# A change to a kernel

A Trainium2 kernel in raw Bass. Each change is traced through the code before it is run; then its result is given, and at the end why.

## The inputs

From the reference program:

~~~python
D_MODEL = 1024
BATCH = 1
SEQ = 256
DEPTH = 2
N_MIXERS = 4
ALPHA = (2.0 * DEPTH) ** 0.25
BETA = (8.0 * DEPTH) ** -0.25
LN_EPS = 1e-5
NEG_INF = -1e30
TINY = 1e-30
ROPE_THETA = 10000.0
MLSTM_HEADS = 8
MLSTM_QK_DIM = D_MODEL // MLSTM_HEADS // 2
MLSTM_V_DIM = D_MODEL // MLSTM_HEADS
MLSTM_CONV = 4
MLSTM_CHUNK = 64
NSA_HEADS = 16
NSA_KV_HEADS = 4
NSA_HEAD_DIM = D_MODEL // NSA_HEADS
CMP_STRIDE = 16
CMP_BLK = 2 * CMP_STRIDE
SEL_BLK = 64
N_SEL = 16
NSA_WINDOW = 512
NSA_QB = 32
FORCE_SCORE = 1e4
DIL_HEADS = 16
DIL_HEAD_DIM = D_MODEL // DIL_HEADS
DIL_GROUPS = ((128, 1), (512, 4), (2048, 16))
POOL_WINDOWS = (2, 4, 8, 16)
POOL_GROUP = D_MODEL // len(POOL_WINDOWS)
N_EXPERTS = 64
TOP_K = 8
N_EXPERT_GROUPS = 8
TOPK_GROUPS = 4
EXPERT_FF = 256
SHARED_FF = 256
ROUTED_SCALE = 2.5
ROW_BLK = 128
PLE_DIM = 256
kernel_name = "hybrid_mlstm_nsa_dilated_pool_moe"
~~~

The reference program's inputs, by name, type and shape:

~~~text
x: float32 [1, 256, 1024]
p: float32 [2, 1, 256, 256]
ln_g: float32 [2, 2, 1024]
ln_b: float32 [2, 2, 1024]
mlstm_w_in: float32 [1, 1024, 3088]
mlstm_conv: float32 [1, 4, 1024]
mlstm_ig_bias: float32 [1, 8]
mlstm_fg_bias: float32 [1, 8]
mlstm_norm_g: float32 [1, 1024]
mlstm_w_out: float32 [1, 1024, 1024]
nsa_w_in: float32 [1, 1024, 2608]
nsa_cmp_pos_k: float32 [1, 32, 64]
nsa_cmp_pos_v: float32 [1, 32, 64]
nsa_cmp_wk: float32 [1, 32, 64, 64]
nsa_cmp_wv: float32 [1, 32, 64, 64]
nsa_w_out: float32 [1, 1024, 1024]
dil_w_in: float32 [0, 1024, 7168]
dil_w_out: float32 [0, 1024, 1024]
pool_w: float32 [0, 4, 256, 256]
pool_scale: float32 [0, 1024]
router_w: float32 [2, 1024, 64]
router_bias: float32 [2, 64]
exp_w_gate: float32 [2, 64, 1024, 256]
exp_w_up: float32 [2, 64, 1024, 256]
exp_w_down: float32 [2, 64, 256, 1024]
sh_w_gate: float32 [2, 1024, 256]
sh_w_up: float32 [2, 1024, 256]
sh_w_down: float32 [2, 256, 1024]
ple_w: float32 [2, 256, 1024]
ple_gate_w: float32 [2, 1024, 1024]
~~~

## The kernel

This version passes the check below. Parts that the changes do not touch are left out, as marked.

~~~python
from contextlib import ExitStack
import numpy as np
# ... lines 3 to 8 stand in the diff
P = 128
D = 1024
T = 256
NT = T // P
KD = D // P
DEPTH = 2
# ... lines 15 to 17 left out
MH, MDK, MDV, MCONV = 8, 64, 128, 4
NH, NG, NDH = 16, 4, 64
NJ = NH // NG
CSTR, CBLK = 16, 32
NCMP = T // CSTR - 1
NE, TOPK, NEG, TOPG, FF = 64, 8, 8, 4, 256
SCALE_R = 2.5
PLE = 256
# ... lines 26 to 34 stand in the diff
    heads = [("S", 0)]
    for h in range(MH):
        heads += ([("S", h + 1)] if h + 1 < MH else []) + [("num", h)]
# ... lines 38 to 40 left out
def nsa_groups():
    units = []
    for u in range(NUNIT + 1):
        units += ([("US", u)] if u < NUNIT else []) + ([("UT", u - 1)] if u else [])
    return ([("x1T", g) for g in range(4)] + ["g", "pos"]
            + ["q0", "q1", "rq0", "q2", "rq1", "q3", "rq2", "kc", "rq3", "vc", "ks", "vs", "rks", "kw", "vw", "rkw"]
# ... lines 47 to 53 stand in the diff
for _layer, _mixer in enumerate((mlstm_groups(), nsa_groups())):
    _before, _after = tail_groups(_layer)
    for _g in [(_layer, g) for g in _mixer] + _before:
# ... lines 57 to 60 left out
    for _g in _after:
# ... lines 62 to 64 left out
LOOP_PIECES = 3 * EPB
PIECE_LOOP, PIECE_MIX, PIECE_OUT, PIECE_SH, PIECE_PLE = [], [], [], [], []
_n = 0
for _layer in range(DEPTH):
# ... lines 69 to 75 left out
    _n += LOOP_PIECES * N_BODIES
    PIECE_PLE.append(_n)
    _n += 5
# ... lines 79 to 85 stand in the diff
for _layer in range(DEPTH):
    _names = ([("qk", g) for g in range(4)] + [("v", g) for g in range(4)] + [("o", g) for g in range(4)] if _layer == 0
              else ["q0", "q1", "q2", "q3", "kc", "vc", "ks", "vs", "kw", "vw"])
    for _j, _g in enumerate(_names):
        USED[PIECE_MIX[_layer] + _j] = ("bank", AT[(_layer, _g)])
    for _j in range(4):
        _rows += 1
        USED[PIECE_OUT[_layer] + _j] = ("rows", _rows)
    USED[PIECE_SH[_layer]] = ("bank", AT[(_layer, "sh_gate")])
    USED[PIECE_SH[_layer] + 1] = ("bank", AT[(_layer, "sh_up")])
    _rows += 1
    USED[PIECE_SH[_layer] + 2] = ("rows", _rows)
# ... lines 98 to 108 stand in the diff
    USED[PIECE_PLE[_layer] + 4] = ("bank", AT[(_layer, ("pg", 3))])
CONST_COLS = {}
def constants():
    parts = []
    def add(name, a):
        a = np.asarray(a, np.float32).reshape(P, -1)
        at = sum(x.shape[1] for x in parts)
        CONST_COLS[name] = (at, at + a.shape[1])
        parts.append(a)
    idx = np.arange(P)
# ... lines 119 to 133 left out
    half = NDH // 2
# ... lines 135 to 143 left out
    add("cos_c", cos)
    add("sin_c", sin)
    t = idx[:, None, None] + P * np.arange(NT)[None, :, None]
# ... lines 147 to 152 stand in the diff
class Chain:
    def __init__(self, eng, semaphore):
        self.eng, self.sem, self.n = eng, semaphore, {}
    def step(self, ins, semaphore=None):
        s = semaphore or self.sem
        self.n[str(s)] = n = self.n.get(str(s), 0) + 1
        ins.then_inc(s, 1)
        self.eng.wait_ge(s, n)
# ... lines 161 to 168 stand in the diff
                sems[name] = ctx.enter_context(nc.semaphore(name))
            return sems[name]
        ring = sb("ring", [P, RING, SLOT])
        x = sb("x", [P, NT, D])
        xT = sb("xT", [P, KD, T])
        z = sb("z", [P, NT, D])
        bufA = sb("bufA", [P, 2048])
        bufB = sb("bufB", [P, NT * MH * (MDV + 1)])
        bufC = sb("bufC", [P, 2048])
        bufD = sb("bufD", [P, 2048])
# ... lines 179 to 182 left out
        silu = sb("silu", [P, 2, 512])
        hid = sb("hid", [P, 2, 512])
        cw_b = sb("cw_b", [P, EPB, T])
# ... lines 186 to 196 stand in the diff
        rank = sb("rank", [P, NT * NEG])
        gcmp = sb("gcmp", [P, NT, NEG, NEG])
        geq = sb("geq", [P, NT, NEG, NEG])
        rsum = sb("rsum", [P, NT])
        lnst = sb("lnst", [P, NT, 2, 6])
        lnmv = sb("lnmv", [P, NT, 2])
# ... lines 203 to 209 stand in the diff
        hst = sb("hst", [P, 6])
        pos_in = sb("pos_in", [CBLK, 2, P])
# ... lines 212 to 216 left out
        cst16 = sb("cst16", [P, NT, NH])
        nden = sb("nden", [P, NT, NH])
# ... lines 219 to 225 stand in the diff
        ident = cst("ident")
        landed = [sem(f"landed{s}") for s in range(RING)]
# ... lines 228 to 234 stand in the diff
            eng.wait_ge(bank_full[AT[g] % NB_WORK], AT[g] // NB_WORK + 1)
            return work[AT[g] % NB_WORK]
        def free(ins, g):
            return ins.then_inc(bank_free[AT[g] % NB_WORK], 1)
        def wait_free(pe, g):
            if AT[g] >= NB_WORK:
                pe.wait_ge(bank_free[AT[g] % NB_WORK], AT[g] // NB_WORK)
            return work[AT[g] % NB_WORK]
        def wait_read(eng, g):
            eng.wait_ge(bank_free[AT[g] % NB_WORK], AT[g] // NB_WORK + 1)
        qk = bufA[:].rearrange("p (c t) -> p c t", c=8)
        v_aug = bufB[:].rearrange("p (t h e) -> p t h e", t=NT, h=MH)
# ... lines 247 to 252 stand in the diff
        hid_flat = hid[:].rearrange("p b c -> p (b c)")
        def decay(h):
# ... lines 255 to 274 left out
        u_p = [silu_flat[:, 0:384], silu_flat[:, 384:768]]
        u_pT = [bufD[:, 0:384], bufD[:, 384:768]]
# ... lines 277 to 282 stand in the diff
            def col(w, lo):
                return w.rearrange("(p k) n -> p k n", k=KD)[:, :, lo:lo + 256]
            def row(w, j, k=KD):
                return w.rearrange("(p k) n -> p k n", k=k)[:, 2 * j:2 * j + 2, :]
            def wait_slot(n, i=0):
                if n >= RING:
                    how, at = USED[n - RING]
                    if how == "rows":
                        sp.wait_ge(rows_used, i * EPB + at)
                    else:
                        sp.wait_ge(bank_full[at % NB_WORK], i * (LOOP_GROUPS // NB_WORK) + (at // NB_WORK + 1))
            def load(n, src):
                wait_slot(n)
                dst = ring[:, n % RING, :].rearrange("p (k n) -> p k n", k=src.shape[1])
                sp.dma_start(dst, src).then_inc(landed[n % RING], 16)
            for layer in range(DEPTH):
                w_in = a["mlstm_w_in" if layer == 0 else "nsa_w_in"][0]
                w_out = a["mlstm_w_out" if layer == 0 else "nsa_w_out"][0]
                n0 = PIECE_MIX[layer]
                for j in range(PIECES_MIX[layer]):
                    if layer == 1 and j < 4:
                        wait_slot(n0 + j)
                        dst = ring[:, (n0 + j) % RING, :].rearrange("p (k c g n) -> p k c g n", k=KD, c=2, g=2)
                        for c in range(2):
                            for par in range(2):
                                lo = ((2 * (j // 2) + par) * NJ + (j % 2) * 2 + c) * NDH
                                src = w_in.rearrange("(p k) n -> p k n", k=KD)[:, :, lo:lo + NDH]
                                sp.dma_start(dst[:, :, c, par, :], src).then_inc(landed[(n0 + j) % RING], 16)
# ... lines 311 to 317 left out
                n0 = PIECE_LOOP[layer]
                exp_w = {k: a[n][layer] for k, n in (("g", "exp_w_gate"), ("u", "exp_w_up"), ("d", "exp_w_down"))}
                for j, (kind, e) in enumerate(BODY):
                    wait_slot(n0 + j)
                    src = exp_w[kind][e].rearrange("(p k) n -> p (k n)", p=P)
                    sp.dma_start(ring[:, (n0 + j) % RING, :], src).then_inc(landed[(n0 + j) % RING], 16)
                with sp.Fori(0, N_BODIES - 1) as i:
                    for j, (kind, e) in enumerate(BODY):
# ... lines 326 to 335 stand in the diff
        @block.gpsimd
        def _(pool):
# ... lines 338 to 345 left out
            pool.dma_start(ln_p[:, 0, :], a["mlstm_norm_g"][0].partition_broadcast(P)).then_inc(sem("ld_norm"), 16)
            for layer in range(DEPTH):
                if layer:
                    pool.wait_ge(sem("cw_ready"), layer)
                pool.dma_start(router[:], a["router_w"][layer].rearrange("(p k) n -> p k n", k=KD)).then_inc(sem("ld_router"), 16)
                pool.dma_start(rbias[:], a["router_bias"][layer].partition_broadcast(P)).then_inc(sem("ld_router"), 16)
                if layer == 1:
# ... lines 353 to 358 left out
                    for i, n in enumerate(("nsa_cmp_wk", "nsa_cmp_wv")):
                        for par in range(2):
                            dst = cmp_w[i][par * NDH:(par + 1) * NDH]
                            pool.dma_start(dst, a[n][0].rearrange("l d e -> d l e")).then_inc(sem("ld_cmpw"), 16)
                for k in range(2):
                    if layer or k:
                        pool.wait_ge(sem("ln_done"), 2 * layer + k)
                    else:
                        pool.wait_ge(sem("norm_g_used"), 1)
                    pool.dma_start(ln_p[:, 0, :], a["ln_g"][layer, k].partition_broadcast(P)).then_inc(sem("ld_ln"), 16)
                    pool.dma_start(ln_p[:, 1, :], a["ln_b"][layer, k].partition_broadcast(P)).then_inc(sem("ld_ln"), 16)
                    if k == 0:
# ... lines 371 to 386 stand in the diff
            def transposes(layer, name, src):
                for g in range(4):
# ... lines 389 to 394 left out
            def piece(n):
                pe.wait_ge(landed[n % RING], landed_value(n))
# ... lines 397 to 412 left out
            def rows_to_acc(srcT, n, j, first, last_piece):
# ... lines 414 to 419 left out
                return last.then_inc(rows_used, 1)
# ... lines 421 to 600 left out
            def tail(layer):
                pe.wait_ge(sem("ln_done"), 2 * layer + 1)
                transposes(layer, "xT", x[:])
                for g in range(4):
                    wait_read(pe, (layer, ("xT", g)))
                pe.wait_ge(sem("ld_router"), 32 * (layer + 1))
                ps = wait_free(pe, (layer, "logits"))
# ... lines 608 to 614 left out
                wait_read(pe, (layer, "sh_up"))
                pe.wait_ge(sem("acc_read"), 2 * layer + 1)
# ... lines 617 to 651 stand in the diff
                ps = wait_free(pe, (layer, "pT"))
                for k in range(2):
# ... lines 654 to 663 left out
                banks = [wait_free(pe, (layer, ("pg", q))) for q in range(4)]
                for j in range(4):
                    w = piece(n + 1 + j).rearrange("p (k c) -> p k c", k=2)
                    for i in range(2):
                        for q in range(4):
                            t, half = q // 2, q % 2
# ... lines 670 to 673 left out
                    if j < 3:
                        last.then_inc(rows_used, 1)
# ... lines 676 to 680 left out
        def _(act):
            af = nc.scalar.activation
            chain = Chain(act, sem("act_step"))
            def mlstm():
                act.wait_ge(sem("gabs"), 1)
                chain.step(af(gbuf[:, 2, :], gbuf[:, 2, :], ACT.Exp, scale=-1.0))
                af(gbuf[:, 2, :], gbuf[:, 2, :], ACT.Ln, bias=1.0).then_inc(sem("glog"), 1)
                act.wait_ge(sem("gneg"), 1)
                af(gbuf[:, 6, :], gbuf[:, 6, :], ACT.Exp).then_inc(sem("grows"), 1)
# ... lines 690 to 696 left out
                for g in range(4):
                    ps = wait_full(act, (0, ("v", g)))
                    src = ps[:, :].rearrange("p (t h e) -> p t h e", t=NT, h=2)
# ... lines 700 to 702 left out
                for g in range(4):
                    ps = wait_full(act, (0, ("o", g)))
                    src = ps[:, :].rearrange("p (t c) -> p t c", t=NT)
# ... lines 706 to 708 left out
            def norm(n):
                act.wait_ge(sem("ln_var"), n)
                af(lnmv[:, :, 1], lnmv[:, :, 1], ACT.Sqrt).then_inc(sem("ln_std"), 1)
            def nsa():
# ... lines 713 to 724 left out
                af(cs_s[:, :, :, 0:NCMP], cs_s[:, :, :, 0:NCMP], ACT.Exp, scale=NDH ** -0.5).then_inc(sem("cs_exp"), 1)
# ... lines 726 to 733 left out
                for u in range(NUNIT):
# ... lines 735 to 745 left out
                       accum_out=nden[:, 1, h:h + 1]).then_inc(sem("u_exp"), 1)
                    if u:
# ... lines 748 to 765 stand in the diff
                    free(af(sig_o[:, q // 2, (q % 2) * 512:(q % 2 + 1) * 512], ps[:, :], ACT.Sigmoid), (layer, ("pg", q)))
            mlstm()
# ... lines 768 to 773 left out
        def _(dve):
            chain = Chain(dve, sem("dve_step"))
            step = chain.step
            copy, ts, tt, stt = nc.vector.tensor_copy, nc.vector.tensor_scalar, nc.vector.tensor_tensor, nc.vector.scalar_tensor_tensor
            def copies_T(layer, name, dst):
                for g in range(4):
                    ps = wait_full(dve, (layer, (name, g)))
# ... lines 781 to 786 stand in the diff
                ts(gbuf[:, 0, :], ps[0:MH, 0:T], gbias[:, 0:1], None, ALU.add)
                free(ts(gbuf[:, 1, :], ps[0:MH, T:2 * T], gbias[:, 1:2], None, ALU.add), (0, "gates"))
                wait_read(dve, (0, "gates"))
                stt(gbuf[:, 2, :], gbuf[:, 1, :], -1.0, gbuf[:, 1, :], ALU.mult, ALU.max).then_inc(sem("gabs"), 1)
# ... lines 791 to 796 left out
                ts(gbuf[:, 5, :], gbuf[:, 5, :], -1.0, None, ALU.mult).then_inc(sem("gneg"), 1)
# ... lines 798 to 800 left out
                for g in range(4):
                    ps = wait_full(dve, (0, ("qk", g)))
                    for c in range(2):
                        ch = 2 * g + c
                        y, src = qk[:, ch, :], ps[:, c * T:(c + 1) * T]
# ... lines 806 to 844 left out
                ts(hmv[:, :, :, 1], hmv[:, :, :, 1], EPS, None, ALU.add).then_inc(sem("hvar"), 1)
# ... lines 846 to 854 left out
                step(last, sem("norm_g_used"))
                for g in range(4):
# ... lines 857 to 865 stand in the diff
                for t in range(NT):
                    for half in range(2):
# ... lines 868 to 872 left out
                ts(lnmv[:, :, 1], lnmv[:, :, 1], EPS, None, ALU.add).then_inc(sem("ln_var"), 1)
# ... lines 874 to 882 left out
                step(last, sem("ln_done"))
            def choose(layer):
                wait_read(dve, (layer, "logits"))
# ... lines 886 to 895 left out
                for t in range(NT):
                    other = g3[:, t, :].unsqueeze(1).to_broadcast([P, NEG, NEG])
                    own = g3[:, t, :].unsqueeze(2).to_broadcast([P, NEG, NEG])
# ... lines 899 to 913 left out
                step(last)
                for t in range(NT):
# ... lines 916 to 927 stand in the diff
                free(copy(posT[:].rearrange("p i l -> p (i l)"), ps[:, 0:2 * CBLK]), (1, "pos"))
                wait_read(dve, (1, "pos"))
# ... lines 930 to 940 left out
                def with_positions(i, name):
                    ps = wait_full(dve, (1, name))
                    for half in range(2):
                        for g in range(2):
                            src = ps[:, g * T:(g + 1) * T].rearrange("p (c l) -> p c l", l=CSTR)
# ... lines 946 to 959 left out
                for par in range(2):
                    rows = slice(par * NDH, (par + 1) * NDH)
# ... lines 962 to 1009 left out
                def gather_half(br, half):
# ... lines 1011 to 1013 left out
                    else:
                        dve.wait_ge(sem("u_pv"), NH * (br - 1) + 8 * (half + 1))
# ... lines 1016 to 1036 left out
                for u in range(NUNIT):
# ... lines 1038 to 1045 left out
                    ts(nmax[:, u % 2, :], nmax[:, u % 2, :], NDH ** -0.5, None, ALU.mult).then_inc(sem("u_max"), 1)
# ... lines 1047 to 1050 left out
            def tail(layer):
                copies_T(layer, "xT", xT)
                choose(layer)
# ... lines 1054 to 1083 stand in the diff
                    step(tt(z[:, t, c], sig_o[:, t, c], acc[:, t, c], ALU.mult))
                    last = tt(x[:, t, c], x[:, t, c], z[:, t, c], ALU.add)
# ... lines 1086 to 1111 left out
~~~

## The check

Each version is built for the chip and then run in the instruction-level simulator with its race detector on. The run must end, and the outputs must be finite and agree with the reference within bounds. A version can fail by a data race, a semaphore race, a deadlock, NaN or inf, wrong values, a read of memory that it has not written, or a refusal by the build. The simulator fills memory that was never written with NaN and refuses most reads of bytes that still belong to an earlier tile.

## Change 1, to the kernel above

~~~diff
--- before.py
+++ after.py
@@ -3,6 +3,8 @@
 import concourse.bass as bass
 from concourse import mybir
 F32 = mybir.dt.float32
+BF16 = mybir.dt.bfloat16
+I32 = mybir.dt.int32
 ALU = mybir.AluOpType
 ACT = mybir.ActivationFunctionType
 AX = mybir.AxisListType
@@ -26,9 +28,13 @@
 SLOT = 2048
 RING = 12
 EPB = 4
+CAP = 64
+NBLK = T // CAP
+NE_PAD = NE + 2
+MORE = 32
 NB_WORK = 4
 def tail_groups(layer):
-    before = [("xT", g) for g in range(4)] + ["logits", "sh_gate", "sh_up", "cwT"]
+    before = [("xT", g) for g in range(4)] + ["logits", "sh_gate", "sh_up", "rank", "xgL", "xgH"]
     after = [("xT2", g) for g in range(4)] + ["pT"] + [("pg", q) for q in range(4)]
     return [(layer, g) for g in before], [(layer, g) for g in after]
 def mlstm_groups():
@@ -47,7 +53,9 @@
             + ["cmp0", "cmp1", "kcrot", "vcT"] + [("cs", t, par) for t in range(NT) for par in range(2)]
             + [("pcT", 0), ("pcT", 1)] + units + [("nT", g) for g in range(4)])
 NUNIT = 2 * NH
-LOOP_GROUPS = 2 * EPB
+BODY_GROUPS = [("gu", 0), ("gu", 1), ("xgL", 1), ("xgH", 1), ("y", 0, 0), ("y", 0, 1),
+               ("gu", 2), ("gu", 3), ("y", 1, 0), ("y", 1, 1), ("xgL", 0), ("xgH", 0)]
+LOOP_GROUPS = len(BODY_GROUPS)
 N_BODIES = NE // EPB
 AT, LOOP_AT = {}, []
 _n = 0
@@ -79,7 +87,8 @@
 def landed_value(n):
     extra = sum(3 for m in range(PIECE_MIX[1], PIECE_MIX[1] + 4) if m <= n and m % RING == n % RING)
     return 16 * (n // RING + 1 + extra)
-BODY = [("g", 0), ("u", 0), ("g", 1), ("u", 1), ("d", 0), ("g", 2), ("u", 2), ("d", 1), ("g", 3), ("u", 3), ("d", 2), ("d", 3)]
+MORE_PIECE = [n + 5 for n in PIECE_PLE]
+BODY = [("g", 0), ("u", 0), ("g", 1), ("u", 1), ("d", 0), ("d", 1), ("g", 2), ("u", 2), ("g", 3), ("u", 3), ("d", 2), ("d", 3)]
 USED = {}
 _rows = 0
 ROWS_BEFORE_LOOP = []
@@ -98,11 +107,13 @@
     ROWS_BEFORE_LOOP.append(_rows)
     for _i in range(N_BODIES):
         for _j, (_kind, _e) in enumerate(BODY):
-            if _kind == "d":
+            if _kind == "d" and _e % 2 == 0:
                 _rows += 1
-                USED[PIECE_LOOP[_layer] + _i * LOOP_PIECES + _j] = ("rows", _rows)
+                _how = ("rows", _rows)
             else:
-                USED[PIECE_LOOP[_layer] + _i * LOOP_PIECES + _j] = ("bank", LOOP_AT[_layer] + _i * LOOP_GROUPS + 2 * _e + (_kind == "u"))
+                _g = ("y", _e // 2, 1) if _kind == "d" else ("gu", _e)
+                _how = ("bank", LOOP_AT[_layer] + _i * LOOP_GROUPS + BODY_GROUPS.index(_g))
+            USED[PIECE_LOOP[_layer] + _i * LOOP_PIECES + _j] = _how
     for _j in range(4):
         _rows += 1
         USED[PIECE_PLE[_layer] + _j] = ("rows", _rows)
@@ -147,6 +158,12 @@
     ok = end[None, None, :] <= t
     add("cmask_add", np.where(ok, 0.0, -BIG))
     add("cmask_mul", np.where(ok, 1.0, 0.0))
+    add("iota", np.broadcast_to(np.arange(CAP)[None, :], (P, CAP)))
+    add("earlier", idx[:, None] < idx[None, :])
+    add("ones", np.ones((P, P)))
+    b = np.arange(1, NBLK)[None, :]
+    add("blk_floor", np.broadcast_to(CAP * b, (P, NE, NBLK - 1)))
+    add("blk_id", np.broadcast_to(NBLK * np.arange(NE)[:, None] + b, (P, NE, NBLK - 1)))
     add("before", np.broadcast_to(np.arange(NEG)[None, :] < np.arange(NEG)[:, None], (P, NEG, NEG)))
     return np.concatenate(parts, 1)
 CONSTS = constants()
@@ -161,8 +178,8 @@
 def build(nc, a, out):
     ctx = ExitStack()
     with ctx:
-        def sb(name, shape):
-            return ctx.enter_context(nc.sbuf_tensor(name, shape, F32))
+        def sb(name, shape, dt=F32):
+            return ctx.enter_context(nc.sbuf_tensor(name, shape, dt))
         sems = {}
         def sem(name):
             if name not in sems:
@@ -186,11 +203,20 @@
         p_in = sb("p_in", [P, NT, PLE])
         pT = sb("pT", [P, 2, T])
         wgates = sb("wgates", [P, KD, 48])
-        cwT = sb("cwT", [NE, T])
+        onehot = sb("onehot", [P, NT, 2, CAP], BF16)
+        weighted_1h = sb("weighted_1h", [P, NT, 2, CAP])
+        scatter = sb("scatter", [P, T])
+        slot_of = sb("slot_of", [P, NT, NE_PAD])
+        more_cand = sb("more_cand", [P, NE, NBLK - 1])
+        more_f = sb("more_f", [P, MORE])
+        more_i = sb("more_i", [P, MORE], I32)
+        more_blk = sb("more_blk", [P, MORE], I32)
+        more_base = sb("more_base", [P, MORE])
+        shifted = sb("shifted", [P, NT])
         score = sb("score", [P, NT, NE])
         biased = sb("biased", [P, NT, NE])
         cand = sb("cand", [P, NT, NE])
-        cw = sb("cw", [P, NT, NE])
+        cw = sb("cw", [P, NT, NE_PAD])
         top8 = sb("top8", [P, NT, 8])
         grp8 = sb("grp8", [P, NT * NEG, 8])
         grp = sb("grp", [P, NT * NEG])
@@ -203,7 +229,6 @@
         conv_in = sb("conv_in", [32, P])
         conv_w = sb("conv_w", [P, 32])
         gbias = sb("gbias", [MH, 2])
-        gbuf = sb("gbuf", [MH, 8, T])
         gtok = sb("gtok", [P, 4, MH])
         den2 = sb("den2", [P, 2])
         hmv = sb("hmv", [P, NT, MH, 2])
@@ -219,7 +244,6 @@
         nmax = sb("nmax", [P, 2, NT])
         acc = ctx.enter_context(nc.psum_tensor("acc", [P, NT, D], F32))
         work = [ctx.enter_context(nc.psum_tensor(f"work{b}", [P, 512], F32)) for b in range(NB_WORK)]
-        cw_dram = nc.dram_tensor("cw_dram", [DEPTH, NE, T], F32, kind="Internal").ap()
         def cst(name):
             lo, hi = CONST_COLS[name]
             return const[:, lo:hi]
@@ -228,7 +252,24 @@
         rows_used = sem("rows_used")
         bank_full = [sem(f"bank_full{b}") for b in range(NB_WORK)]
         bank_free = [sem(f"bank_free{b}") for b in range(NB_WORK)]
-        ld_cwb = [sem(f"ld_cwb{e}") for e in range(EPB)]
+        loop_uses = LOOP_GROUPS // NB_WORK
+        more_landed = [[sem(f"more_landed{layer}{k}") for k in "gud"] for layer in range(DEPTH)]
+        more_done = [sem(f"more_done{layer}") for layer in range(DEPTH)]
+        more = [{n: sem(f"more_{n}{layer}") for n in ("hot", "xg", "xg_read", "gu", "silu", "hid", "y", "y_read", "own")} for layer in range(DEPTH)]
+        def loop_bank(layer, g):
+            n = LOOP_AT[layer] + BODY_GROUPS.index(g)
+            return n % NB_WORK, n // NB_WORK
+        def loop_full(eng, layer, g, i):
+            b, use = loop_bank(layer, g)
+            eng.wait_ge(bank_full[b], i * loop_uses + (use + 1))
+            return work[b]
+        def loop_wait_free(pe, layer, g, i):
+            b, use = loop_bank(layer, g)
+            pe.wait_ge(bank_free[b], i * loop_uses + use)
+            return work[b]
+        def loop_read(eng, layer, g, i, last_body=False):
+            b, use = loop_bank(layer, g)
+            eng.wait_ge(bank_free[b], i * loop_uses + (use + 1 - (loop_uses if last_body else 0)))
         def full(ins, g):
             return ins.then_inc(bank_full[AT[g] % NB_WORK], 1)
         def wait_full(eng, g):
@@ -247,6 +288,7 @@
         sig_o = bufC[:].rearrange("p (t c) -> p t c", t=NT)
         hm = bufD[:].rearrange("p (t h e) -> p t h e", t=NT, h=MH)
         hm_flat = bufD[:].rearrange("p (t c) -> p t c", t=NT)
+        gbuf = bufD[0:MH, :].rearrange("p (r t) -> p r t", r=8)
         mixT = bufA[:].rearrange("p (k t) -> p k t", k=KD)
         z_flat = z[:].rearrange("p t c -> p (t c)")
         silu_flat = silu[:].rearrange("p b c -> p (b c)")
@@ -277,6 +319,13 @@
         def head_rows(h):
             g = h // NJ
             return slice((g % 2) * NDH, (g % 2 + 1) * NDH), g // 2, (g // 2) * NJ + h % NJ
+        x_part = [bufA[:].bitcast(BF16).rearrange("p (s t d) -> p s t d", s=2, t=NT)[:, s] for s in range(2)]
+        x_part.append(bufC[:].bitcast(BF16).rearrange("p (s t d) -> p s t d", s=2, t=NT)[:, 0])
+        x_rest = bufD[:].rearrange("p (t d) -> p t d", t=NT)
+        xg = z[:, 1, :].rearrange("p (k c) -> p k c", k=KD)
+        y_sb = z[:, 0, :]
+        sil_e = [silu[:, 0, 128 * b:128 * (b + 1)] for b in range(2)]
+        hid_e = [hid[:, 0, 128 * b:128 * (b + 1)] for b in range(2)]
         block = ctx.enter_context(nc.Block())
         @block.sync
         def _(sp):
@@ -326,10 +375,22 @@
                         wait_slot(n0 + LOOP_PIECES + j, i)
                         src = exp_w[kind][bass.ds(i * EPB + (EPB + e), 1)].rearrange("a (p k) n -> p (a k n)", p=P)
                         sp.dma_start(ring[:, (n0 + j) % RING, :], src).then_inc(landed[(n0 + j) % RING], 16)
+                n0 = MORE_PIECE[layer]
+                for j in range(3):
+                    wait_slot(n0 + j)
+                sp.wait_ge(more_done[layer], 1)
+                with sp.Fori(0, MORE) as m:
+                    block_id = sp.value_load(more_i[0:1, bass.ds(m, 1)], min_val=0, max_val=NE * NBLK - 1)
+                    with sp.If(block_id > 0):
+                        sp.wait_ge(more_done[layer], m + 1)
+                        for j, kind in enumerate("gud"):
+                            src = exp_w[kind][bass.ds(block_id // NBLK, 1)].rearrange("a (p k) n -> p (a k n)", p=P)
+                            sp.dma_start(ring[:, (n0 + j) % RING, :], src).then_inc(more_landed[layer][j], 16)
                 n0 = PIECE_PLE[layer]
                 load(n0, row(a["ple_w"][layer], 0, 2))
                 for j in range(4):
                     load(n0 + 1 + j, row(a["ple_gate_w"][layer], j))
+                sp.wait_ge(sem("experts_done"), layer + 1)
             sp.wait_ge(sem("ple_done"), DEPTH)
             sp.dma_start(out[0].rearrange("(t p) d -> p t d", p=P), x[:]).then_inc(sem("stored"), 16)
             sp.wait_ge(sem("stored"), 16)
@@ -371,16 +432,11 @@
                         if layer:
                             wait_read(pool, (0, "pT"))
                         pool.dma_start(p_in[:], a["p"][layer, 0].rearrange("(t p) d -> p t d", p=P)).then_inc(sem("ld_p"), 16)
-                        wait_read(pool, (layer, "cwT"))
-                        pool.dma_start(cw_dram[layer], cwT[:]).then_inc(sem("cw_stored"), 16)
-                        pool.wait_ge(sem("cw_stored"), 16 * (layer + 1))
-                        for e in range(EPB):
-                            pool.dma_start(cw_b[:, e, :], cw_dram[layer, e].partition_broadcast(P)).then_inc(ld_cwb[e], 16)
-                        with pool.Fori(0, N_BODIES - 1) as i:
-                            for e in range(EPB):
-                                pool.wait_ge(sem("hid_ready"), i * EPB + (layer * (NE + 1) + 1 + e + 1))
-                                src = cw_dram[layer][bass.ds(i * EPB + (EPB + e), 1)].rearrange("a t -> (a t)").partition_broadcast(P)
-                                pool.dma_start(cw_b[:, e, :], src).then_inc(ld_cwb[e], 16)
+                        pool.wait_ge(sem("x_part"), 3 * layer + 1)
+                        tt = nc.gpsimd.tensor_tensor
+                        tt(x_rest, x[:], x_part[0], ALU.subtract).then_inc(sem("x_rest"), 1)
+                        pool.wait_ge(sem("x_part"), 3 * layer + 2)
+                        tt(x_rest, x_rest, x_part[1], ALU.subtract).then_inc(sem("x_rest"), 1)
         @block.tensor
         def _(pe):
             mm = nc.tensor.matmul
@@ -617,35 +673,133 @@
                 hid_v = hid[:].rearrange("p b (f t) -> p b f t", f=2)
                 rows_to_acc(hid_v[:, 1], n + 2, 0, True, True)
                 pe.wait_ge(sem("cw_ready"), layer + 1)
-                ps = wait_free(pe, (layer, "cwT"))
-                for t in range(NT):
-                    last = nc.tensor.transpose(ps[0:NE, t * P:(t + 1) * P], cw[:, t, :], ident)
-                full(last, (layer, "cwT"))
-                g0, n0 = LOOP_AT[layer], PIECE_LOOP[layer]
-                uses = LOOP_GROUPS // NB_WORK
+                ps = wait_free(pe, (layer, "rank"))
+                mm(ps[:, 0:NE], cst("earlier"), cand[:, 0, :], start=True, stop=True)
+                mm(ps[:, NE:2 * NE], cst("ones"), cand[:, 0, :], start=True, stop=False)
+                mm(ps[:, NE:2 * NE], cst("earlier"), cand[:, 1, :], start=False, stop=True)
+                mm(ps[:, 2 * NE:3 * NE], cst("ones"), cand[:, 0, :], start=True, stop=False)
+                last = mm(ps[:, 2 * NE:3 * NE], cst("ones"), cand[:, 1, :], start=False, stop=True)
+                full(last, (layer, "rank"))
+                def gather(banks, n_slots):
+                    per = KD // len(banks)
+                    last = []
+                    for k in range(KD):
+                        dst = banks[k // per][:, (k % per) * n_slots:(k % per + 1) * n_slots]
+                        for s in range(3):
+                            for t in range(NT):
+                                hot = onehot[:, t].rearrange("p b c -> p (b c)")[:, 0:n_slots]
+                                ins = mm(dst, x_part[s][:, t, k::KD], hot, start=(s == 0 and t == 0), stop=(s == 2 and t == NT - 1))
+                        if k % per == per - 1:
+                            last.append(ins)
+                    return last
+                def gate_up(ps, w_gate, w_up, slots):
+                    for i, w in enumerate((w_gate, w_up)):
+                        w = w.rearrange("p (k c) -> p k c", k=KD)
+                        for c in range(2):
+                            for k in range(KD):
+                                dst = ps[:, (2 * i + c) * CAP:(2 * i + c + 1) * CAP]
+                                last = mm(dst, w[:, k, c::2], xg[:, k, slots], start=(k == 0), stop=(k == KD - 1))
+                    return last
+                def down(banks, rows, h, w):
+                    w = w.rearrange("p (k c) -> p k c", k=2)
+                    last = []
+                    for half in range(2):
+                        for k in range(2):
+                            ins = mm(banks[half][rows, :], h[:, k * CAP:(k + 1) * CAP], w[:, k, half * 512:(half + 1) * 512],
+                                     start=(k == 0), stop=(k == 1))
+                        last.append(ins)
+                    return last
+                def turn_onehot(ps, n_slots):
+                    for t in range(NT):
+                        src = weighted_1h[:, t].rearrange("p b c -> p (b c)")[:, 0:n_slots]
+                        last = nc.tensor.transpose(ps[0:n_slots, 256 + t * P:256 + (t + 1) * P], src, ident)
+                    return last
+                def scatter_add(n_slots):
+                    for t in range(NT):
+                        for half in range(2):
+                            last = mm(acc[:, t, half * 512:(half + 1) * 512], scatter[0:n_slots, t * P:(t + 1) * P],
+                                      y_sb[0:n_slots, half * 512:(half + 1) * 512], start=False, stop=True, skip_group_check=True)
+                    return last
+                pe.wait_ge(sem("x_part"), 3 * (layer + 1))
+                pe.wait_ge(sem("hot_ready"), layer * (NE // 2 + 1) + 1)
+                banks = [wait_free(pe, (layer, n)) for n in ("xgL", "xgH")]
+                for n, last in zip(("xgL", "xgH"), gather(banks, 2 * CAP)):
+                    full(last, (layer, n))
+                n0 = PIECE_LOOP[layer]
                 with pe.Fori(0, N_BODIES) as i:
-                    for j, (kind, e) in enumerate(BODY):
-                        n = n0 + j
-                        w = ring[:, n % RING, :]
+                    def loop_piece(kind, e):
+                        n = n0 + BODY.index((kind, e))
                         pe.wait_ge(landed[n % RING], i * 16 + landed_value(n))
-                        if kind == "d":
-                            wv = w.rearrange("p (k c) -> p k c", k=2)
-                            pe.wait_ge(sem("hid_ready"), i * EPB + (layer * (NE + 1) + 1 + e + 1))
-                            for k in range(2):
-                                for t in range(NT):
+                        return ring[:, n % RING, :]
+                    def loop_fills(ins, g):
+                        ins.then_inc(bank_full[loop_bank(layer, g)[0]], 1)
+                    for pair in range(2):
+                        for b in range(2):
+                            e = 2 * pair + b
+                            w = [loop_piece(k, e) for k in "gu"]
+                            ps = loop_wait_free(pe, layer, ("gu", e), i)
+                            if b == 0:
+                                if pair:
+                                    loop_read(pe, layer, ("xgL", 1), i)
+                                    loop_read(pe, layer, ("xgH", 1), i)
+                                else:
+                                    loop_read(pe, layer, ("xgL", 0), i, last_body=True)
+                                    loop_read(pe, layer, ("xgH", 0), i, last_body=True)
+                            last = gate_up(ps, w[0], w[1], slice(b * CAP, (b + 1) * CAP))
+                            if b == 0:
+                                loop_fills(last, ("gu", e))
+                                if pair:
                                     for half in range(2):
-                                        last = mm(acc[:, t, half * 512:(half + 1) * 512], hid_v[:, e % 2, k, t * P:(t + 1) * P],
-                                                  wv[:, k, half * 512:(half + 1) * 512], start=False, stop=True, skip_group_check=True)
-                            last.then_inc(rows_used, 1)
-                        else:
-                            g = g0 + 2 * e + (kind == "u")
-                            wv = w.rearrange("p (k c) -> p k c", k=KD)
-                            pe.wait_ge(bank_free[g % NB_WORK], i * uses + g // NB_WORK)
-                            ps = work[g % NB_WORK]
-                            for c in range(2):
-                                for k in range(KD):
-                                    last = mm(ps[:, c * T:(c + 1) * T], wv[:, k, c::2], xT[:, k, :], start=(k == 0), stop=(k == KD - 1))
-                            last.then_inc(bank_full[g % NB_WORK], 1)
+                                        loop_read(pe, layer, ("y", 0, half), i)
+                                    scatter_add(2 * CAP)
+                            else:
+                                pe.wait_ge(sem("weighted_ready"), i * 2 + (layer * (NE // 2 + 1) + pair + 1))
+                                loop_fills(turn_onehot(ps, 2 * CAP), ("gu", e))
+                        if pair == 0:
+                            pe.wait_ge(sem("hot_ready"), i * 2 + (layer * (NE // 2 + 1) + 2))
+                            banks = [loop_wait_free(pe, layer, (n, 1), i) for n in ("xgL", "xgH")]
+                            for n, last in zip(("xgL", "xgH"), gather(banks, 2 * CAP)):
+                                loop_fills(last, (n, 1))
+                        banks = [loop_wait_free(pe, layer, ("y", pair, half), i) for half in range(2)]
+                        for b in range(2):
+                            e = 2 * pair + b
+                            pe.wait_ge(sem("hid_ready"), i * EPB + (layer * NE + e + 1))
+                            w = loop_piece("d", e)
+                            last = down(banks, slice(b * CAP, (b + 1) * CAP), hid_e[b], w)
+                            if b == 0:
+                                last[1].then_inc(rows_used, 1)
+                            else:
+                                for half in range(2):
+                                    loop_fills(last[half], ("y", pair, half))
+                    pe.wait_ge(sem("hot_ready"), i * 2 + (layer * (NE // 2 + 1) + 3))
+                    banks = [loop_wait_free(pe, layer, (n, 0), i) for n in ("xgL", "xgH")]
+                    for n, last in zip(("xgL", "xgH"), gather(banks, 2 * CAP)):
+                        loop_fills(last, (n, 0))
+                    for half in range(2):
+                        loop_read(pe, layer, ("y", 1, half), i)
+                    loop_read(pe, layer, ("gu", 3), i)
+                    scatter_add(2 * CAP)
+                for g in BODY_GROUPS[-NB_WORK:]:
+                    loop_read(pe, layer, g, N_BODIES - 1)
+                pe.wait_ge(more_done[layer], 1)
+                s = more[layer]
+                with pe.Fori(0, MORE) as m:
+                    block_id = pe.value_load(more_i[0:1, bass.ds(m, 1)], min_val=0, max_val=NE * NBLK - 1)
+                    with pe.If(block_id > 0):
+                        pe.wait_ge(s["hot"], m + 1)
+                        gather([work[0]], CAP)[0].then_inc(s["xg"], 1)
+                        w = []
+                        for j in range(3):
+                            pe.wait_ge(more_landed[layer][j], m * 16 + 16)
+                            w.append(ring[:, (MORE_PIECE[layer] + j) % RING, :])
+                        pe.wait_ge(s["xg_read"], m + 1)
+                        gate_up(work[1], w[0], w[1], slice(0, CAP))
+                        turn_onehot(work[1], CAP).then_inc(s["gu"], 1)
+                        pe.wait_ge(s["hid"], m + 1)
+                        down(work[2:4], slice(0, CAP), hid_e[0], w[2])[1].then_inc(s["y"], 1)
+                        pe.wait_ge(s["y_read"], m + 1)
+                        scatter_add(CAP).then_inc(more_done[layer], 1)
+                pe.drain().then_inc(sem("experts_done"), 1)
                 pe.wait_ge(sem("ln_done"), 2 * layer + 2)
                 transposes(layer, "xT2", x[:])
                 pe.wait_ge(sem("ld_p"), 16 * (layer + 1))
@@ -748,18 +902,39 @@
                         turned(u - 1)
                 turned(NUNIT - 1)
             def tail(layer):
+                act.wait_ge(sem("ln_done"), 2 * layer + 1)
+                nc.scalar.copy(x_part[0], x[:]).then_inc(sem("x_part"), 1)
                 ps = wait_full(act, (layer, "logits"))
                 free(af(score[:].rearrange("p t e -> p (t e)"), ps[:, 0:NT * NE], ACT.Sigmoid), (layer, "logits"))
+                for s in range(1, 3):
+                    act.wait_ge(sem("x_rest"), 2 * layer + s)
+                    nc.scalar.copy(x_part[s], x_rest).then_inc(sem("x_part"), 1)
                 ps = wait_full(act, (layer, "sh_gate"))
                 free(af(silu[:, 1, :], ps[:, :], ACT.Silu), (layer, "sh_gate"))
-                wait_read(act, (layer, "sh_up"))
-                g0, uses = LOOP_AT[layer], LOOP_GROUPS // NB_WORK
+                ps = wait_full(act, (layer, "xgL"))
+                free(nc.scalar.copy(xg[:, 0:4, :].rearrange("p k c -> p (k c)"), ps[:, :]), (layer, "xgL"))
                 with act.Fori(0, N_BODIES) as i:
-                    for e in range(EPB):
-                        g = g0 + 2 * e
-                        act.wait_ge(bank_full[g % NB_WORK], i * uses + (g // NB_WORK + 1))
-                        act.wait_ge(sem("hid_ready"), i * EPB + (layer * (NE + 1) + e))
-                        af(silu[:, e % 2, :], work[g % NB_WORK][:, :], ACT.Silu).then_inc(bank_free[g % NB_WORK], 1)
+                    def read(ins, g):
+                        ins.then_inc(bank_free[loop_bank(layer, g)[0]], 1)
+                    for pair in range(2):
+                        for b in range(2):
+                            ps = loop_full(act, layer, ("gu", 2 * pair + b), i)
+                            af(sil_e[b], ps[:, 0:2 * CAP], ACT.Silu).then_inc(sem("silu_ready"), 1)
+                        for g, dst in (((("xgL", 1), xg), (("y", 0, 0), None)) if pair == 0 else ((("y", 1, 0), None), (("xgL", 0), xg))):
+                            ps = loop_full(act, layer, g, i)
+                            if dst is None:
+                                read(nc.scalar.copy(y_sb[:, 0:512], ps[:, :]), g)
+                            else:
+                                read(nc.scalar.copy(xg[:, 0:4, :].rearrange("p k c -> p (k c)"), ps[:, :]), g)
+                act.wait_ge(more_done[layer], 1)
+                s = more[layer]
+                with act.Fori(0, MORE) as m:
+                    block_id = act.value_load(more_i[0:1, bass.ds(m, 1)], min_val=0, max_val=NE * NBLK - 1)
+                    with act.If(block_id > 0):
+                        act.wait_ge(s["xg"], m + 1)
+                        nc.scalar.copy(xg[:, :, 0:CAP], work[0][:, :].rearrange("p (k c) -> p k c", k=KD)).then_inc(s["xg_read"], 1)
+                        act.wait_ge(s["gu"], m + 1)
+                        af(sil_e[0], work[1][:, 0:2 * CAP], ACT.Silu).then_inc(s["silu"], 1)
                 norm(2 * layer + 2)
                 for q in range(4):
                     ps = wait_full(act, (layer, ("pg", q)))
@@ -781,6 +956,8 @@
                     free(copy(dst[:, 2 * g:2 * g + 2, :].rearrange("p k t -> p (k t)"), ps[:, :]), (layer, (name, g)))
             def mlstm():
                 copies_T(0, "x0T", xT)
+                nc.vector.memset(slot_of[:], -1.0)
+                step(nc.vector.memset(cw[:], 0.0))
                 step(nc.vector.memset(gbuf[:, 7, :], 1.0))
                 ps = wait_full(dve, (0, "gates"))
                 dve.wait_ge(sem("ld_gbias"), 32)
@@ -857,9 +1034,13 @@
                     wait_read(dve, (0, ("o", g)))
                 tt(bufD[:], bufD[:], bufC[:], ALU.mult).then_inc(sem("mix_ready"), 1)
                 copies_T(0, "mT", mixT)
+            iota_pair = cst("iota").unsqueeze(1).unsqueeze(1).to_broadcast([P, NT, 2, CAP])
             def norm(n):
                 layer, k = (n - 1) // 2, (n - 1) % 2
-                dve.wait_ge(rows_used, ROWS_BEFORE_LOOP[layer] + (NE if k else -1))
+                if k == 0:
+                    dve.wait_ge(rows_used, ROWS_BEFORE_LOOP[layer] - 1)
+                else:
+                    dve.wait_ge(sem("experts_done"), layer + 1)
                 for t in range(NT):
                     last = stt(z[:, t, :], x[:, t, :], ALPHA, acc[:, t, :], ALU.mult, ALU.add)
                 step(last, sem("acc_read"))
@@ -916,12 +1097,34 @@
                     last = nc.vector.match_replace(cand[:, t, :], top8[:, t, :], biased[:, t, :], -3e38)
                 step(last)
                 step(tt(cand[:], cand[:], biased[:], ALU.not_equal))
-                step(tt(cw[:], cand[:], score[:], ALU.mult))
-                step(nc.vector.reduce_sum(rsum[:], cw[:], axis=AX.X))
+                step(tt(cw[:, :, 0:NE], cand[:], score[:], ALU.mult))
+                step(nc.vector.reduce_sum(rsum[:], cw[:, :, 0:NE], axis=AX.X))
                 step(nc.vector.reciprocal(rsum[:], rsum[:]))
                 for t in range(NT):
-                    last = ts(cw[:, t, :], cw[:, t, :], rsum[:, t:t + 1], SCALE_R, ALU.mult, ALU.mult)
+                    last = ts(cw[:, t, 0:NE], cw[:, t, 0:NE], rsum[:, t:t + 1], SCALE_R, ALU.mult, ALU.mult)
                 last.then_inc(sem("cw_ready"), 1)
+            def assign_slots(layer):
+                ps = wait_full(dve, (layer, "rank"))
+                step(stt(slot_of[:, :, 0:NE], ps[:, 0:2 * NE].rearrange("p (t e) -> p t e", t=NT), 1.0, cand[:], ALU.add, ALU.mult))
+                step(ts(slot_of[:, :, 0:NE], slot_of[:, :, 0:NE], -1.0, None, ALU.add))
+                more_v = more_cand[:].rearrange("p e b -> p (e b)")
+                count = ps[:, 2 * NE:3 * NE].unsqueeze(2).to_broadcast([P, NE, NBLK - 1])
+                free(tt(more_cand[:], count, cst("blk_floor").rearrange("p (e b) -> p e b", e=NE), ALU.is_gt), (layer, "rank"))
+                wait_read(dve, (layer, "rank"))
+                make_hot(0)
+                step(tt(more_v, more_v, cst("blk_id"), ALU.mult))
+                for r in range(MORE // 8):
+                    step(nc.vector.max(more_f[:, 8 * r:8 * r + 8], more_v))
+                    step(nc.vector.match_replace(more_v, more_f[:, 8 * r:8 * r + 8], more_v, 0.0))
+                step(copy(more_i[:], more_f[:]))
+                step(ts(more_blk[:], more_i[:], NBLK - 1, None, ALU.bitwise_and))
+                step(ts(more_base[:], more_blk[:], float(CAP), None, ALU.mult), more_done[layer])
+            def make_hot(first):
+                slot = slot_of[:, :, bass.ds(first, 2)].unsqueeze(3).to_broadcast([P, NT, 2, CAP])
+                tt(onehot[:], iota_pair, slot, ALU.is_equal).then_inc(sem("hot_ready"), 1)
+            def make_weighted(first):
+                weight = cw[:, :, bass.ds(first, 2)].unsqueeze(3).to_broadcast([P, NT, 2, CAP])
+                tt(weighted_1h[:], onehot[:], weight, ALU.mult).then_inc(sem("weighted_ready"), 1)
             def nsa():
                 copies_T(1, "x1T", xT)
                 ps = wait_full(dve, (1, "pos"))
@@ -1054,30 +1257,72 @@
                 ps = wait_full(dve, (layer, "sh_up"))
                 wait_read(dve, (layer, "sh_gate"))
                 free(tt(hid[:, 1, :], silu[:, 1, :], ps[:, :], ALU.mult), (layer, "sh_up"))
-                ps = wait_full(dve, (layer, "cwT"))
-                free(copy(cwT[:], ps[0:NE, 0:T]), (layer, "cwT"))
-                nc.vector.memset(rsum[:], 0.0).then_inc(sem("hid_ready"), 1)
-                g0, uses = LOOP_AT[layer], LOOP_GROUPS // NB_WORK
+                assign_slots(layer)
+                hot0 = layer * (NE // 2 + 1)
+                dve.wait_ge(sem("hot_ready"), hot0 + 1)
+                make_weighted(0)
+                ps = wait_full(dve, (layer, "xgH"))
+                free(copy(xg[:, 4:8, :].rearrange("p k c -> p (k c)"), ps[:, :]), (layer, "xgH"))
                 with dve.Fori(0, N_BODIES) as i:
-                    for e in range(EPB):
-                        g = g0 + 2 * e + 1
-                        dve.wait_ge(bank_full[g % NB_WORK], i * uses + (g // NB_WORK + 1))
-                        dve.wait_ge(bank_free[(g - 1) % NB_WORK], i * uses + ((g - 1) // NB_WORK + 1))
-                        s = silu[:, e % 2, :]
-                        tt(s, s, work[g % NB_WORK][:, :], ALU.mult).then_inc(bank_free[g % NB_WORK], 1)
-                        dve.wait_ge(rows_used, i * EPB + (ROWS_BEFORE_LOOP[layer] + e - 1))
-                        dve.wait_ge(ld_cwb[e], i * 16 + (16 * layer * N_BODIES + 16))
-                        dve.wait_ge(bank_free[g % NB_WORK], i * uses + (g // NB_WORK + 1))
-                        s3 = s.rearrange("p (f t) -> p f t", f=2)
-                        h3 = hid[:, e % 2, :].rearrange("p (f t) -> p f t", f=2)
-                        w3 = cw_b[:, e, :].unsqueeze(1).to_broadcast([P, 2, T])
-                        last = tt(h3, s3, w3, ALU.mult)
-                        last.then_inc(sem("hid_ready"), 1)
+                    def read(ins, g):
+                        ins.then_inc(bank_free[loop_bank(layer, g)[0]], 1)
+                    def hidden(pair, b):
+                        e = 2 * pair + b
+                        ps = loop_full(dve, layer, ("gu", e), i)
+                        dve.wait_ge(sem("silu_ready"), i * EPB + (layer * NE + e + 1))
+                        tt(hid_e[b], sil_e[b], ps[:, 2 * CAP:4 * CAP], ALU.mult).then_inc(sem("hid_ready"), 1)
+                        return ps
+                    for pair in range(2):
+                        if pair == 0:
+                            dve.wait_ge(sem("weighted_ready"), i * 2 + (hot0 + 1))
+                            make_hot(i * EPB + 2)
+                        ps = hidden(pair, 0)
+                        dve.wait_ge(sem("hid_ready"), i * EPB + (layer * NE + 2 * pair + 1))
+                        read(nc.vector.memset(rsum[:], 0.0), ("gu", 2 * pair))
+                        ps = hidden(pair, 1)
+                        read(copy(scatter[:], ps[:, 256:512]), ("gu", 2 * pair + 1))
+                        dve.wait_ge(sem("hot_ready"), i * 2 + (hot0 + pair + 2))
+                        if pair == 0:
+                            make_weighted(i * EPB + 2)
+                            ps = loop_full(dve, layer, ("xgH", 1), i)
+                            read(copy(xg[:, 4:8, :].rearrange("p k c -> p (k c)"), ps[:, :]), ("xgH", 1))
+                            dve.wait_ge(sem("weighted_ready"), i * 2 + (hot0 + 2))
+                            make_hot(i * EPB + EPB)
+                            ps = loop_full(dve, layer, ("y", 0, 1), i)
+                            read(copy(y_sb[:, 512:1024], ps[:, :]), ("y", 0, 1))
+                        else:
+                            make_weighted(i * EPB + EPB)
+                            ps = loop_full(dve, layer, ("y", 1, 1), i)
+                            read(copy(y_sb[:, 512:1024], ps[:, :]), ("y", 1, 1))
+                            ps = loop_full(dve, layer, ("xgH", 0), i)
+                            read(copy(xg[:, 4:8, :].rearrange("p k c -> p (k c)"), ps[:, :]), ("xgH", 0))
+                s = more[layer]
+                dve.wait_ge(sem("weighted_ready"), hot0 + NE // 2 + 1)
+                with dve.Fori(0, MORE) as m:
+                    block_id = dve.value_load(more_i[0:1, bass.ds(m, 1)], min_val=0, max_val=NE * NBLK - 1)
+                    with dve.If(block_id > 0):
+                        dve.wait_ge(more_done[layer], m + 1)
+                        e = block_id // NBLK
+                        ts(shifted[:], slot_of[:, :, bass.ds(e, 1)].rearrange("p t e -> p (t e)"), more_base[:, bass.ds(m, 1)], None,
+                           ALU.subtract).then_inc(s["own"], 1)
+                        dve.wait_ge(s["own"], m * 2 + 1)
+                        iota = cst("iota").unsqueeze(1).to_broadcast([P, NT, CAP])
+                        tt(onehot[:, :, 0, :], iota, shifted[:].unsqueeze(2).to_broadcast([P, NT, CAP]), ALU.is_equal).then_inc(s["own"], 1)
+                        dve.wait_ge(s["own"], m * 2 + 2)
+                        weight = cw[:, :, bass.ds(e, 1)].to_broadcast([P, NT, CAP])
+                        tt(weighted_1h[:, :, 0, :], onehot[:, :, 0, :], weight, ALU.mult).then_inc(s["hot"], 1)
+                        dve.wait_ge(s["gu"], m + 1)
+                        dve.wait_ge(s["silu"], m + 1)
+                        tt(hid_e[0], sil_e[0], work[1][:, 2 * CAP:4 * CAP], ALU.mult)
+                        copy(scatter[0:CAP, :], work[1][0:CAP, 256:512]).then_inc(s["hid"], 1)
+                        dve.wait_ge(s["y"], m + 1)
+                        copy(y_sb[0:CAP, 0:512], work[2][0:CAP, :])
+                        copy(y_sb[0:CAP, 512:1024], work[3][0:CAP, :]).then_inc(s["y_read"], 1)
                 norm(2 * layer + 2)
                 copies_T(layer, "xT2", xT)
                 ps = wait_full(dve, (layer, "pT"))
                 free(copy(pT[:].rearrange("p k t -> p (k t)"), ps[:, :]), (layer, "pT"))
-                dve.wait_ge(rows_used, ROWS_BEFORE_LOOP[layer] + NE + 1)
+                dve.wait_ge(rows_used, ROWS_BEFORE_LOOP[layer] + NE // 2 + 1)
                 for q in range(4):
                     t, c = q // 2, slice((q % 2) * 512, (q % 2 + 1) * 512)
                     wait_read(dve, (layer, ("pg", q)))
~~~

### Trace

1. The diff in order.
- Constants: CAP=64, NBLK=4, NE_PAD=66, MORE=32. "cwT" gives way to "rank", "xgL", "xgH". LOOP_GROUPS goes from 8 to 12.
- BODY is reordered. USED gives a ring piece "rows" only for d0 and d2; d1 and d3 go to the bank of `("y", _e // 2, 1)`.
- Constant columns: iota, earlier, ones, blk_floor, blk_id.
- SBUF: onehot, weighted_1h, scatter, slot_of and the more_* tiles are added. cwT and the separate gbuf are removed; gbuf now aliases bufD.
- Semaphores: more_landed, more_done, more, and loop_bank helpers in place of ld_cwb.
- Views: x_part in bufA/bufC, x_rest in bufD, xg and y_sb in z, sil_e and hid_e.
- SP: a dynamic loop for extra blocks and a wait on experts_done.
- Pool: two subtractions in place of the cw_dram traffic.
- PE, ACT, DVE: the loop is rewritten around gather, gate_up, down and scatter_add, followed by a 32-trip conditional loop.

2. Space. The new constants are 64+128+128+192+192 = 704 columns, 2816 bytes. The new tiles come to 512+1024+1024+528+768+4*128+8 bytes, plus 16 for cw. Removed are 8192 (gbuf) and 1024 (cwT). The total shrinks.

3. Splitting x. ACT copies x to x_part[0] after ln_done, Pool waits x_part at 3*layer+1 and subtracts, and ACT waits x_rest at 2*layer+1 before x_part[1]. Pool waits 3*layer+2 before it overwrites x_rest, so that ACT copy has finished. PE waits `3 * (layer + 1)`. Each handover has its own value. The Pool operands are all in SBUF, which suits the Trainium skill's PSUM rule that GpSimd cannot touch PSUM.

4. Does gather fit the banks? Two banks, per=4, 4*128 = 512 fp32 columns, exactly one 2 KiB bank. Stationary and moving operands are both bf16. The start flag comes once per k group, and groups in a bank run one after another, so a clear of the written bits hits only finished groups.

5. Slots. slot_of = (rank+1)*cand-1, so unchosen tokens hold -1. The last body, i=15, calls make_hot(64), reading columns 64 and 65. These are the pad, set by `nc.vector.memset(slot_of[:], -1.0)`; cw's pad is 0. In bounds and written.

6. Onehot reuse inside a body. `make_hot(i * EPB + 2)` overwrites the tile the previous gather read. DVE has already waited for xgH full, which PE sends after that gather, and for weighted_ready, which covers its own read. The second make_hot follows the ("xgH", 1) wait. weighted_1h is rewritten after gu1 is full, whose signal is on the transposes that read it. No unordered pair there.

7. xg, y_sb and scatter. PE reads xg for pair 1 after loop_read of ("xgL", 1) and ("xgH", 1). The scatter copy of pair 0 frees gu1 (group 1), and the same bank's next group is index 5, ("y", 0, 1), whose loop_wait_free comes before scatter_add. DVE rewrites scatter for pair 1 after gu3 is full, issued behind that scatter_add. The matmuls complete in program order by the Trainium skill's TensorE page, so this holds.

8. Bank counts. 12 groups over 4 banks gives 3 uses per bank per body. loop_full and loop_wait_free add `i * loop_uses`, and SP's bank branch adds `i * (LOOP_GROUPS // NB_WORK)`, also 3. These agree.

9. Row counts. How many rows_used increments does one body make now? PE: `if b == 0: last[1].then_inc(rows_used, 1)`, for pair 0 and pair 1, so 2. The table agrees: `_rows += 1` only when `_e % 2 == 0`. DVE's later wait, `ROWS_BEFORE_LOOP[layer] + NE // 2 + 1`, agrees as well: 16*2 = 32. scatter_add increments nothing in the loop.

10. Who still waits on rows_used with a loop stride? SP's wait_slot, outside every hunk: `sp.wait_ge(rows_used, i * EPB + at)`, with EPB = 4. The hunk offsets agree with this: old 277 maps to new 319, that hunk adds 7 lines, and old 326 maps to new 375, so the number of lines between the two hunks is unchanged. The stride is 4 per trip against 2 increments per body.

11. Trips by hand, with R = ROWS_BEFORE_LOOP[0]. LOOP_PIECES = RING = 12, so `wait_slot(n0 + LOOP_PIECES + j, i)` looks up USED[n0+j], the body 0 entry. For j=4 (d0), at = R+1; for j=10 (d2), at = R+2.
- i=0, loading body 1: waits R+1 and R+2. Body 0 supplies both.
- i=1, loading body 2: j=0 to 3 wait on banks, which body 1 supplies. At j=4 the wait is 4+R+1 = R+5.
- After body 1 rows_used is R+4. The next increment comes from d0 of body 2.

12. Can PE reach R+5 without that load? In body 2 it runs gate_up for experts 0 and 1, the gather, then `w = loop_piece("d", e)` with e=0, waiting landed at `2 * 16 + landed_value(n)`. That load is exactly the one SP is holding. PE waits for SP and SP waits for PE's increment. DVE and ACT then stall on y(0, .), which never fills. Nothing else printed increments rows_used while PE stands there: rows_to_acc and the ple groups are PE's too. The cycle is certain and independent of data.

13. Remaining places. The extra-block loop has its own semaphores: more_landed reaches m*16+16 and more_done is m+1. At most 31 extra blocks exist for 2048 assignments, so 32 trips suffice. Ring slots reused by later pieces are guarded by the experts_done wait. gbuf in bufD shares bytes with hm; the lines that last read gbuf and write hm are left out, so that stays undecided.

14. Weighing. The printed loop traffic before body 2 is ordered, and the operands seen are legal. The SP row wait in layer 0 at trip i=1 asks for R+5 when only R+4 can be reached, on every schedule. The gbuf alias would be met earlier if it raced, but no printed line shows that. The forecast is a hang in the first expert loop.

Verdict before the run: it deadlocks (chance of passing: 3 in 100).

### Result

The version deadlocked.

~~~text
DeadlockException: Deadlock detected!
simulate(): machine quiescent with 24 timeline(s) still parked — deadlock:
  Core 0: PE waits for SP, SP waits for PE.
  The program has branches, so an instruction said to be still to come may never run.
  Core 0: PE is stuck at I-1184 (Matmult, kernel.py:708): landed11 (Sem111) is 48 and must be >= 64. SP I-136 (DMACopy, kernel.py:377) adds 16 on each pass of its loop, and SP is stuck in that loop at I-136; 4 more instructions would add to it.
  Core 0: SP is stuck at I-136 (DMACopy, kernel.py:377): rows_used (Sem112) is 9 and must be >= 10. PE I-1187 (Matmult, kernel.py:708) adds 1 on each pass of its loop, and PE is stuck in 
~~~

## Trying a fix

Steps 10 to 12 found this: rows_used at 9, needed 10, is R+4 against R+5 at trip i=1, and landed11 at 48, needed 64, is the held d0 load. The stride must be the two increments per body, EPB // 2.

~~~diff
--- before.py
+++ after.py
@@ -338,5 +338,5 @@
                     how, at = USED[n - RING]
                     if how == "rows":
-                        sp.wait_ge(rows_used, i * EPB + at)
+                        sp.wait_ge(rows_used, i * (EPB // 2) + at)
                     else:
                         sp.wait_ge(bank_full[at % NB_WORK], i * (LOOP_GROUPS // NB_WORK) + (at // NB_WORK + 1))
~~~

At trip i the waits become R+2i+1 and R+2i+2, exactly the d0 and d2 increments of the body whose slots are refilled, in both layers. Waits outside the loop pass i=0 and keep their value. No space or count changes. The remaining risk is a second fault behind the hang, in the extra-block loop or in layer 1; the printed handovers there look ordered, which outweighs the unseen lines. Chance of passing: 83 in 100.

The patched version passed the check.

The pass confirms that the stride was the fault, and in that run the extra-block loop and layer 1, named as risks in the forecast, failed no check, though no message shows whether any trip found `block_id > 0`, so the guarded body of that loop may not have run; the patched version was not run on a chip. The patch cures the fault: each row wait again asks for the last use of the slot it refills. It adds no order beyond that and gives up nothing of the change. No other printed wait needs the same mend.

## Why change 1 failed

The rule is counter arithmetic from the code: a wait inside a loop that is meant to meet the same increment of each trip, on a semaphore that is not reset or lowered between trips, must step by the increments that one trip makes. A larger step asks for increments that come later or never, and a smaller one lets the wait pass early. Before the change each of the four down pieces of a body added one to `rows_used`, so `EPB` was the right stride. Both waits of the cycle are real semaphore waits that nothing else can meet, so a chip would hang too, though that was not run.

The trace in hindsight. The forecast was right. Step 11 decided it, with steps 9 and 10 supplying the two rates and step 12 closing the cycle. In step 13 the `gbuf` alias in `bufD` rested on left-out lines and was left undecided; the patched version has the same alias, and its pass raised no race there in the simulator.

To carry over. When a change alters how many times a semaphore is incremented per loop trip, recompute the per-trip stride of every wait on it, including waits on other engines in helpers outside the diff, and run the second trip by hand, since the first has stride times zero.
